# A change to a kernel

A Trainium2 kernel in raw Bass. Each change is traced through the code before it is run; then its result is given, and at the end why.

## The inputs

From the reference program:

~~~python
D_MODEL = 1024
BATCH = 1
SEQ = 512
DEPTH = 2
GRID_W = 64
CTX_LEN = 256
NORM_EPS = 1e-6
NA_HEADS = 8
NA_HEAD_DIM = 64
NA_WIDTH = NA_HEADS * NA_HEAD_DIM
NA_MAX_ROWS = 8
NA_COLS = 16
HY_WIDTH = D_MODEL - NA_WIDTH
HY_ORDER = 2
HY_SHORT = 3
HY_EMB = 33
HY_BANDS = (HY_EMB - 1) // 2
HY_FFN = 64
HY_MIN_DECAY = math.log(1e-2) / 1.5
HY_MAX_DECAY = math.log(1e-2) / 0.3
EVEN_IN = 3 * NA_WIDTH + (HY_ORDER + 1) * HY_WIDTH
RW_HEAD = 64
RW_HEADS = D_MODEL // RW_HEAD
RW_DECAY_LORA = 64
RW_AAA_LORA = 64
RW_GATE_LORA = 160
RW_GN_EPS = 64e-5
FFN_HIDDEN = -(-8 * D_MODEL // (3 * 256)) * 256
N_EVEN = (DEPTH + 1) // 2
N_ODD = DEPTH // 2
kernel_name = 'hybrid_natten_hyena_rwkv7_dit'
~~~

The reference program's inputs, by name, type and shape:

~~~text
x: float32 [1, 512, 1024]
c: float32 [1, 1024]
ctx: float32 [1, 256, 1024]
c_ctx: float32 [1024]
mod_w: float32 [2, 1024, 6144]
mod_b: float32 [2, 6144]
norm_g: float32 [2, 4, 1024]
ffn_w1: float32 [2, 1024, 2816]
ffn_w3: float32 [2, 1024, 2816]
ffn_w2: float32 [2, 2816, 1024]
mix_w_in: float32 [1, 1024, 3072]
mix_w_out: float32 [1, 1024, 1024]
na_rpb: float32 [1, 8, 15, 31]
hy_short_w: float32 [1, 3, 1536]
hy_short_b: float32 [1, 1536]
hy_pos_w1: float32 [1, 33, 64]
hy_pos_b1: float32 [1, 64]
hy_pos_w2: float32 [1, 64, 64]
hy_pos_b2: float32 [1, 64]
hy_pos_w3: float32 [1, 64, 2048]
hy_sin_freq: float32 [1, 64]
hy_skip: float32 [1, 2, 512]
rw_mu: float32 [1, 6, 1024]
rw_w_rkv: float32 [1, 3, 1024, 1024]
rw_w_o: float32 [1, 1024, 1024]
rw_w0: float32 [1, 2, 1024]
rw_w1: float32 [1, 2, 1024, 64]
rw_w2: float32 [1, 2, 64, 1024]
rw_a0: float32 [1, 2, 1024]
rw_a1: float32 [1, 2, 1024, 64]
rw_a2: float32 [1, 2, 64, 1024]
rw_g1: float32 [1, 1024, 160]
rw_g2: float32 [1, 160, 1024]
rw_k_k: float32 [1, 1024]
rw_k_a: float32 [1, 1024]
rw_r_k: float32 [1, 2, 16, 64]
rw_ln_w: float32 [1, 1024]
rw_ln_b: float32 [1, 1024]
~~~

## The kernel

This version passes the check below. Parts that the changes do not touch are left out, as marked.

~~~python
import concourse.bass as bass
from concourse import mybir
from contextlib import ExitStack
import numpy as np
import math
F32 = mybir.dt.float32
F32R = mybir.dt.float32r
ALU = mybir.AluOpType
ACT = mybir.ActivationFunctionType
AX_X = mybir.AxisListType.X
D = 1024
L = 512
C = 256
T = L + C
CT = D // 128
F = 2816
FT = F // 128
HALF = T // 2
GRID = 64
ROWS = L // GRID
WIN = 16
NH = 8
HW = 512
# ... lines 24 to 27 left out
CH = 64
# ... lines 29 to 33 left out
SLOTS = 4
SLOT_K = 11
HP = T + 3
# ... lines 37 to 61 left out
    lo, hi = math.log(1e-2) / 1.5, math.log(1e-2) / 0.3
# ... lines 63 to 78 left out
def hybrid_dit_kernel(nc, a, out):
    ctx = ExitStack()
    with ctx:
        def sb(name, shape, dt=F32):
            return ctx.enter_context(nc.sbuf_tensor(name, shape, dt))
        def sem(name):
            return ctx.enter_context(nc.semaphore(name))
        PS = ctx.enter_context(nc.psum_tensor("PS", [128, 8, 512], F32))
# ... lines 87 to 99 stand in the diff
        Hpad = Hraw[:, :].rearrange("p (c t) -> p c t", c=CT)
        Y = sb("Y", [128, CT, T])
        Yf = Y[:, :, :].rearrange("p c t -> p (c t)")
        P = sb("P", [128, 24, T])
        Pf = P[:, :, :].rearrange("p c t -> p (c t)")
        WR = sb("WR", [128, SLOTS, SLOT_K, 128])
        WRf = WR[:, :, :, :].rearrange("p s k m -> p (s k m)")
        TMPN = 9624
        TMP = sb("TMP", [128, TMPN])
# ... lines 109 to 115 left out
        EXTRA = sb("extra", [128, 2304])
        def carve(base, sizes):
            views, at = [], 0
            for n in sizes:
                views.append(base[:, at:at + n])
                at += n
            assert at <= base.shape[1], (at, base.shape)
            return views
        def col(k):
            return PC[:, k:k + 1]
# ... lines 126 to 128 left out
        SW_COL, SB_COL, SKIP_COL, MU_COL = (PBASE[2] + x for x in (0, 36, 48, 56))
        W0_COL, A0_COL, KK_COL, KA_COL, RK_COL, LNW_COL, LNB_COL = (PBASE[3] + x for x in (0, 16, 32, 40, 48, 64, 72))
        def halves(bank, n=T):
            if n == T:
                return PS[:, bank:bank + 2, 0:HALF]
            return PS[:, bank, 0:n]
        def as_halves(ap, n=T):
            return ap.rearrange("p (h t) -> p h t", h=2) if n == T else ap
# ... lines 137 to 150 left out
        w_full = [sem(f"w_full{s}") for s in range(SLOTS)]
        slots_used = sem("slots_used")
# ... lines 153 to 164 left out
        SQ, ROOT, SCL, GATE, _ = carve(TMP, [2 * T, T, 2 * T, 2 * T, 0])
        SQ = SQ.rearrange("p (s t) -> p s t", s=2)
        SCL = SCL.rearrange("p (s t) -> p s t", s=2)
        GATE = GATE.rearrange("p (s t) -> p s t", s=2)
        class Dense:
            def __init__(self, name, kind, groups, base, w, rhs, dest, n=T, lo=None):
                self.lo = lo
                self.kind, self.groups, self.base, self.w, self.rhs, self.dest, self.n = \
                    kind, groups, base, w, rhs, dest, n
                self.units = 4 if kind == "plain" else 2
                self.unit_free = sem(name + "_banks_free")
                self.done = groups * self.units + self.units
        def tile_of_weights(w, m, k0, k1):
            return w[bass.ds(m, 1), :, k0:k1, :].rearrange("a p k c -> (a p) k c")
        def dense_load(sp, d, first=False):
            def group(i, wait):
                for s in range(SLOTS):
                    if wait:
                        sp.wait_ge(slots_used, 4 * (d.base - 1) + 4 * i + s + 1)
                    if d.kind == "plain":
                        sp.dma_start(WR[:, s, 0:CT, :], tile_of_weights(d.w, 4 * i + s, 0, CT))\
                          .then_inc(w_full[s], 16)
                    elif d.kind == "gate":
                        sp.dma_start(WR[:, s, 0:CT, :], tile_of_weights(d.w[s % 2], 2 * i + s // 2, 0, CT))\
                          .then_inc(w_full[s], 16)
                    else:
                        k0 = SLOT_K * (s % 2)
                        sp.dma_start(WR[:, s, :, :], tile_of_weights(d.w, 2 * i + s // 2, k0, k0 + SLOT_K))\
                          .then_inc(w_full[s], 16)
            if first:
                group(0, False)
            with sp.Fori(1 if first else 0, d.groups) as i:
                group(i, True)
        H_R = HR[:, 0:CT * T].rearrange("p (c t) -> p c t", c=CT)
        WH = TMPR[:, 7 * T:7 * T + SLOTS * 1024].rearrange("p (s k m) -> p s k m", s=SLOTS, m=128)
        weights_hi = sem("weights_hi")
        weights_split = sem("weights_split")
        input_hi = sem("input_hi")
        input_split = sem("input_split")
        def split_weights_pool(pool, d, before):
            with pool.Fori(0, d.groups) as i:
                for s in range(SLOTS):
                    pool.wait_ge(w_full[s], 16 * (i + d.base + 1))
# ... lines 208 to 221 stand in the diff
                        w_hi, w_lo = WH[:, s, k, :], WRR[:, s, k, :]
                        for p, (w, x) in enumerate(((w_hi, d.rhs(k)), (w_hi, d.lo(k)), (w_lo, d.rhs(k)))):
                            for h0, h1, b in (((0, HALF, 0), (HALF, T, 1)) if d.n == T else ((0, L, 0),)):
                                last = nc.tensor.matmul(PS[:, 2 * s + b, 0:h1 - h0], w, x[:, h0:h1],
                                                        start=k + p == 0, stop=k == CT - 1 and p == 2)
                    last.then_inc(slots_used, 1)
        def dense_pe(pe, d, ready=None):
            with pe.Fori(0, d.groups) as i:
                for s in range(SLOTS):
                    u = s if d.kind == "plain" else s // 2
                    bank = 2 * s if d.kind != "long" else 4 * u
                    begins = d.kind != "long" or s % 2 == 0
                    ends = d.kind != "long" or s % 2 == 1
                    if d.kind == "plain" or s % 2 == 0:
                        pe.wait_ge(d.unit_free, d.units * i + u + 1)
                    pe.wait_ge(w_full[s], 16 * (i + d.base + 1))
                    k0, kn = (SLOT_K * (s % 2), SLOT_K) if d.kind == "long" else (0, CT)
                    for k in range(kn):
                        if ready and s == 0:
                            pe.wait_ge(ready[0], ready[1] + k + 1)
                        for h0, h1, b in (((0, HALF, 0), (HALF, T, 1)) if d.n == T else ((0, L, 0),)):
                            last = nc.tensor.matmul(
                                PS[:, bank + b, 0:h1 - h0], WR[:, s, k, :], d.rhs(k0 + k)[:, h0:h1],
                                start=begins and k == 0, stop=ends and k == kn - 1)
                    last.then_inc(slots_used, 1)
        def dense_evict_act(act, d):
            if d.kind != "gate":
                act.sem_inc(d.unit_free, d.units)
            with act.Fori(0, d.groups) as i:
                for u in range(d.units):
                    last_slot = u if d.kind == "plain" else (2 * u if d.kind == "gate" else 2 * u + 1)
                    bank = 2 * u if d.kind == "plain" else 4 * u
                    act.wait_ge(slots_used, 4 * d.base + 4 * i + last_slot + 1)
                    if d.kind == "gate":
                        nc.scalar.activation(as_halves(GATE[:, u, 0:d.n], d.n), halves(bank, d.n), ACT.Silu)\
                          .then_inc(silu_ready, 1)
                    else:
                        act.wait_ge(consts_in, CONST_DMAS)
                        dst = d.dest[:, bass.ds(d.units * i + u, 1), 0:d.n].rearrange("p a t -> p (a t)")
                        nc.scalar.activation(as_halves(dst, d.n), halves(bank, d.n), ACT.Copy)\
                          .then_inc(d.unit_free, 1)
        def gate_evict_dve(v, d, silu_base):
            v.sem_inc(d.unit_free, d.units)
            with v.Fori(0, d.groups) as i:
                for u in range(2):
                    v.wait_ge(slots_used, 4 * d.base + 4 * i + 2 * u + 2)
                    v.wait_ge(silu_ready, silu_base + 2 * i + u + 1)
                    dst = d.dest[:, bass.ds(2 * i + u, 1), 0:d.n].rearrange("p a t -> p (a t)")
# ... lines 270 to 275 stand in the diff
                if t >= 2 or q > 0:
                    act.wait_ge(sq_used, q * CT + t - 1)
                nc.scalar.activation(SQ[:, t % 2, 0:n], src(t), ACT.Square).then_inc(sq_ready, 1)
            act.wait_ge(sq_used, q * CT + CT)
            nc.scalar.activation(as_halves(ROOT[:, 0:n], n), halves(0, n), ACT.Sqrt, bias=small[:, 0:1])\
              .then_inc(root_ready, 1)
# ... lines 282 to 289 left out
        def norm_scale_dve(v, q, src, n, residual=None, split=None, gains=0, between=None):
            def lower(t):
                hi, raw, lo, before = split
                v.wait_ge(input_hi, before + t + 1)
                nc.vector.tensor_tensor(lo(t), raw(t), hi(t).bitcast(F32), ALU.subtract).then_inc(input_split, 1)
# ... lines 295 to 319 left out
        def norm_shift_act(act, q, n, l, k, dest, split=None):
            def upper(t):
                hi, raw, _, before = split
                act.wait_ge(normed, NORMED_BASE[q] + t + 1)
                nc.scalar.activation(hi(t), raw(t), ACT.Copy).then_inc(input_hi, 1)
            for t in range(CT):
# ... lines 326 to 328 left out
                for s0, s1, w in segs(n):
                    j = (0 if k == 0 else 24) + t
                    last = nc.scalar.activation(dest(t, s0, s1), SCL[:, t % 2, s0:s1], ACT.Identity,
                                                bias=modT[:, l, j, w:w + 1], scale=DER[:, l, k, w, t:t + 1])
                last.then_inc(normed, 1)
# ... lines 334 to 339 stand in the diff
            def start(self, i):
                assert i is None or self.k in (0, self.per), (self.k, self.per)
                self.turn, self.k = i * self.per, 0
            def link(self, ins):
                self.k += 1
                ins.then_inc(self.s, 1)
# ... lines 346 to 350 left out
        KEYCOL = (0, 8, 24, 32)
        SC, PT, ST = carve(WRf, [4 * L, 4 * L, 32])
        SC = SC.rearrange("p (s t) -> p s t", s=4)
        PT = PT.rearrange("p (s k q) -> p s k q", s=4, k=4)
        ST = ST.rearrange("p (s x) -> p s x", s=4)
        VT, _ = carve(Yf, [2 * 10 * 128, 0])
        VT = VT.rearrange("p (b k c) -> p b k c", b=2, k=10)
# ... lines 358 to 475 left out
            def out(u):
                act.wait_ge(pv_done, u + 1)
                src = PS[:, 6, 0:128]
                h = H[:, u // 6, :]
                if latent(u):
                    src, dst = src.rearrange("p (r c) -> p r c", c=16), by_column(h, u)
                else:
                    dst = queries(h, u)
                nc.scalar.activation(dst, src, ACT.Copy)\
                  .then_inc(attn_out, 1)
# ... lines 486 to 591 left out
        AB = AB.rearrange("p (a k w) -> p a k w", a=2, k=4)
# ... lines 593 to 938 left out
        def output_act(act):
            for k in range(4):
                for h in range(2):
                    act.wait_ge(out_T, 2 * k + h + 1)
                    nc.scalar.activation(Yf[:, 1024 * k + 512 * h:1024 * k + 512 * h + 512],
                                         PS[:, 2 * (k % 3) + 2 + h, :], ACT.Copy).then_inc(out_sb, 1)
# ... lines 945 to 949 left out
        Hf = lambda t, s0, s1: H[:, t, s0:s1]
        inproj = Dense("inproj", "plain", 6, 0, a["mix_w_in"], lambda k: H_R[:, k, :], P,
                       lo=lambda k: YR[:, k, :])
# ... lines 953 to 967 stand in the diff
        xx_ready = sem("xx_ready")
# ... lines 969 to 977 stand in the diff
                     (1, WR[:, 1, 0:CT, 0:GR], g1[:, :, 128:GLORA], w_full[1])]
            for s, name in ((2, "rw_w1"), (3, "rw_a1")):
                for e in range(2):
                    parts.append((s, WR[:, s, 0:CT, 64 * e:64 * e + 64],
                                  a[name][0, e].rearrange("(k p) r -> p k r", p=128), (w_full[s], back_in)[e]))
            for s, dst, src, signal in parts:
# ... lines 984 to 990 stand in the diff
                    pe.wait_ge(back_in, 32)
                for k in range(CT):
                    pe.wait_ge(mix_ready, 8 * max(s - 1, 0) + k + 1)
                    for h0, h1, b in (((0, HALF, 0), (HALF, T, 1)) if n == T else ((0, L, 0),)):
                        last = nc.tensor.matmul(PS[0:m, 2 * s + b, 0:h1 - h0], WR[:, s, k, 0:m], x[:, k, h0:h1],
                                                start=k == 0, stop=k == CT - 1)
                last.then_inc(slots_used, 1)
        def mixes_act(act):
            u = 4 * LORA
            act.wait_ge(slots_used, u + 1)
            nc.scalar.activation(GH, PS[:, 0, 0:L], ACT.Tanh, scale=0.5).then_inc(lora_hid, 1)
            act.wait_ge(slots_used, u + 2)
            nc.scalar.activation(GH2[0:GR, :], PS[0:GR, 2, 0:L], ACT.Tanh, scale=0.5).then_inc(lora_hid, 1)
            act.wait_ge(slots_used, u + 3)
            nc.scalar.activation(as_halves(TH), halves(4), ACT.Tanh).then_inc(lora_hid, 1)
            act.wait_ge(slots_used, u + 4)
            nc.scalar.activation(as_halves(AH), halves(6), ACT.Copy).then_inc(lora_hid, 1)
        def mixes_dve(v):
            v.wait_ge(pads_set, 3)
            for t in range(CT):
                v.wait_ge(normed, NORMED_BASE[4] + t + 1)
                for s0, s1, _ in segs():
                    ins = nc.vector.tensor_tensor(XX[:, t, s0:s1], padded(t, s0, s1, -1), padded(t, s0, s1, 1), ALU.add)
                ins.then_inc(xx_ready, 1)
                v.wait_ge(xx_ready, 2 * t + 1)
                for s0, s1, _ in segs():
                    ins = nc.vector.scalar_tensor_tensor(XX[:, t, s0:s1], XX[:, t, s0:s1], 0.5, padded(t, s0, s1),
# ... lines 1018 to 1038 stand in the diff
        NX = NCH
        BK = 16
        NBLK = NX * 2 * (TC // BK)
# ... lines 1042 to 1052 stand in the diff
        ENDS = ENDS.rearrange("p (b e x) -> p b e x", b=2, e=2)
        RT = RT.rearrange("p (b e t) -> p b e t", b=2, e=2)
        ACC = ACC.rearrange("p (b t) -> p b t", b=2)
        AM = AM.rearrange("p (b e h j t) -> p b e h j t", b=2, e=2, h=2, j=6)
        KM, WI, OBV, BVT = (x.rearrange("p (e h j t) -> p e h j t", e=2, h=2, j=6) for x in (KM, WI, OBV, BVT))
        CD = CD.rearrange("p (e h w j t) -> p e h w j t", e=2, h=2, w=2, j=4)
        VTT = VTT.rearrange("p (j c) -> p j c", j=6)
        TOKB, TOKK, KINT = (x.rearrange("p (e j c) -> p e j c", e=2, j=6) for x in (TOKB, TOKK, KINT))
        XY = XY.rearrange("p (a h j t) -> p a h j t", a=4, h=2, j=6)
        MT, NE = (x.rearrange("p (e w j t) -> p e w j t", e=2, w=2, j=6) for x in (MT, NE))
        RSTEP = RSTEP.rearrange("p (w e j t) -> p w e j t", w=2, e=2, j=4)
        MK = MK.rearrange("p (e a t) -> p e a t", e=2, a=2)
        LV = LV.rearrange("p (l d t) -> p l d t", l=2, d=2)
        OKT = WI
        BLK, YB, PROD, XB = (x[0:NBLK, :] for x in (BLK, YB, PROD, XB))
        PW0, PA0, PKK, PKA, PRK, PLW, PLB = 0, 2, 4, 5, 6, 8, 9
        x_keep = nc.dram_tensor("x_keep", (128, CT, L), F32, kind="Internal").ap()
        vkr_dram = nc.dram_tensor("vkr_dram", (3, CT, 128, T), F32, kind="Internal").ap()
        blk_dram = nc.dram_tensor("blk_dram", (2, NX, 2, 4, BK, BK), F32, kind="Internal").ap()
# ... lines 1072 to 1078 stand in the diff
        lora2_in = sem("lora2_in")
        gate2_in = sem("gate2_in")
# ... lines 1081 to 1087 left out
        dve_done = sem("dve_done")
# ... lines 1089 to 1093 left out
        class Marks(dict):
            def __init__(self, eng_sem, order):
                super().__init__()
                self.sem, self.made = eng_sem, 0
                for it in range(-2, CT):
                    for ahead, names in order:
                        if 0 <= it + ahead < CT:
                            for name in names.split():
                                self[name, it + ahead] = len(self) + 1
# ... lines 1103 to 1114 left out
        DV = Marks(dve_done, (
            (0, "w16_0 w16_1"), (1, "scan_0"), (0, "x16_0 y16_0 x16_1 y16_1"),
            (1, "kin_0 first_0 ends_0 rt_0 rate_0"), (0, "w32_0 w32_1"), (1, "ba_0 bt_0 scan_1"), (0, "y32_0 y32_1"),
            (1, "kd_0 acc_0 kt_0 mA_0 kin_1 first_1 ends_1 rt_1 rate_1 ba_1 bt_1"), (0, "m_0 m_1"), (1, "mA_1"),
            (0, "n_0 n_1 r"), (1, "kd_1 acc_1 kt_1 accr"),
            (0, "st0_1 st1_1 bonus st0_2 st1_2"), (1, "mK_0"), (0, "st0_3 st1_3"), (1, "mCD_0"), (0, "st0_4 st1_4"),
# ... lines 1121 to 1141 left out
            return c + l if e == 0 else c[::-1] + l[::-1]
        ROUNDS = [(it, it + 1, it + 2) for it in range(-2, CT)]
# ... lines 1144 to 1166 stand in the diff
            w2, a2 = (a[name][0].rearrange("e r (c d) -> c (e r) d", d=128) for name in ("rw_w2", "rw_a2"))
            g2, g2s = (a["rw_g2"][0, r0:r1, :].rearrange("r (c d) -> c r d", d=128) for r0, r1 in ((0, 128), (128, GLORA)))
            for i, n, c in ROUNDS:
                if here(c):
                    if c:
                        sp.wait_ge(pe_done, PEM["l11", n])
                    sp.dma_start(W2S, w2[c]).then_inc(lora2_in, 16)
                    sp.dma_start(A2S, a2[c]).then_inc(lora2_in, 16)
                    if c:
                        sp.wait_ge(dve_done, DV["accr", n])
                    sp.dma_start(KDIR, vkr_dram[1, c]).then_inc(keys_in, 16)
                    sp.dma_start(RDIR, vkr_dram[2, c, :, 0:L]).then_inc(keys_in, 16)
                if here(n):
                    sp.wait_ge(dve_done, DV["mA_1", n])
                    blocks = AM[:, n % 2].rearrange("p e h j t -> p (e h j) t")
                    for p in range(2):
                        for b in range(4):
                            at = 64 * p + BK * b
# ... lines 1185 to 1494 left out
        def scan_act(act):
# ... lines 1496 to 1511 left out
            for i, n, c in ROUNDS:
# ... lines 1513 to 1544 left out
                if here(c):
                    act.wait_ge(pe_done, PEM["kk", c])
# ... lines 1547 to 1549 left out
                if here(i):
                    act.wait_ge(dve_done, DV["cen", i])
# ... lines 1552 to 1557 left out
                if here(i):
                    act.wait_ge(pe_done, PEM["var", i])
                    AC.done(nc.scalar.activation(FIN, PS[:, 3, 0:L], ACT.Sqrt, scale=1.0 / CH, bias=small[:, 3:4]),
                            "groot", i)
        def scan_dve(v):
            v.wait_ge(gains_ready, NMOD)
            nc.vector.tensor_scalar(PC[:, W0_COL:W0_COL + 32], PC[:, W0_COL:W0_COL + 32], 0.5, None, ALU.mult)\
# ... lines 1565 to 1571 stand in the diff
                return PS[:, b:b + 2, 0:HALF].rearrange("p h (j t) -> p h j t", t=TC)
            def masked(b, mask):
                return mask.unsqueeze(1).broadcast_to([128, 2, 6, TC])
# ... lines 1575 to 1638 left out
            for i, n, c in ROUNDS:
# ... lines 1640 to 1720 left out
                if here(i):
# ... lines 1722 to 1724 left out
                    DV.done(nc.vector.scalar_tensor_tensor(YS, YS, pcol(PLW, i), FIN, ALU.mult, ALU.mult), "f1", i)
                    after("f1", i)
                    DV.done(nc.vector.scalar_tensor_tensor(YS, YS, pcol(PLB, i), EB, ALU.add, ALU.add), "f2", i)
# ... lines 1728 to 1743 stand in the diff
            inputs_sp(sp)
            inproj_sp(sp)
            attn_sp(sp)
# ... lines 1747 to 1759 stand in the diff
            norm_pe(pe, 0, T, lambda e: e.wait_ge(consts_in, CONST_DMAS))
            mod_early_pe(pe)
# ... lines 1762 to 1766 left out
            hyena_pe(pe)
            pe.wait_ge(z_done, 16)
# ... lines 1769 to 1797 stand in the diff
        def _(act):
            inputs_act(act)
            act.wait_ge(consts_set, 3)
            norm_squares_act(act, 0, lambda t: X[:, t, :], T, lambda e, t: e.wait_ge(x_in[t // 4], 16))
# ... lines 1802 to 1808 left out
            dense_evict_act(act, outproj)
            norm_squares_act(act, 1, lambda t: Y[:, t, :], T, lambda e, t: e.wait_ge(outproj.unit_free, outproj.done))
            norm_squares_act(act, 2, lambda t: X[:, t, :], T, lambda e, t: e.wait_ge(x_updated, t + 1))
# ... lines 1812 to 1846 stand in the diff
            inputs_dve(v)
            norm_scale_dve(v, 0, lambda t: X[:, t, :], T, split=SPLIT[0], between=lambda: mod_cols_dve(v, 0))
# ... lines 1849 to 1851 left out
            mlp_dve(v, chain)
            hyena_dve(v, chain)
# ... lines 1854 to 1867 stand in the diff
        "hy_sin_freq", "hy_skip", "rw_mu", "rw_w_rkv", "rw_w_o", "rw_w0", "rw_w1", "rw_w2", "rw_a0", "rw_a1",
        "rw_a2", "rw_g1", "rw_g2", "rw_k_k", "rw_k_a", "rw_r_k", "rw_ln_w", "rw_ln_b"]
PARAMS = ("c", "c_ctx", "norm_g", "mod_b", "hy_short_w", "hy_short_b", "hy_skip", "rw_mu", "rw_w0", "rw_a0", "rw_k_k",
          "rw_k_a", "rw_r_k", "rw_ln_w", "rw_ln_b")
def neighbourhood_bias(rpb):
    row, col = np.arange(ROWS), np.arange(GRID).reshape(4, 16)
    key = np.array([0, 8, 24, 32])[:, None] + np.arange(32)
    first = np.clip(col - WIN // 2, 0, GRID - WIN)[:, :, None]
    inside = (key[:, None] >= first) & (key[:, None] < first + WIN)
    at = np.where(inside, key[:, None] - col[:, :, None] + WIN - 1, 2 * WIN - 1)
    down = row[None, :] - row[:, None] + ROWS - 1
    padded = np.pad(rpb, ((0, 0), (0, 0), (0, 1)), constant_values=-1e30)
    table = padded[:, down[None, :, None, None, :, None], at.reshape(4, 1, 16, 4, 1, 8)]
    return table.reshape(NH // 2, 2, 4, 128, 256).transpose(0, 3, 1, 2, 4).reshape(NH // 2, 128, 2048)
def layouts(x):
    tiles = lambda w: w.reshape(*w.shape[:-2], w.shape[-2] // 128, 128, w.shape[-1] // 128, 128)
    out = {name: v for name, v in x.items() if name not in PARAMS + ("x", "ctx")}
    out["params"] = np.concatenate([x[name].reshape(-1, 128) for name in PARAMS]).T
# ... lines 1886 to 1892 stand in the diff
    out["rw_w_rkv"] = tiles(x["rw_w_rkv"][0]).transpose(0, 3, 2, 1, 4)
# ... lines 1894 to 1910 left out
~~~

## The check

Each version is built for the chip and then run in the instruction-level simulator with its race detector on. The run must end, and the outputs must be finite and agree with the reference within bounds. A version can fail by a data race, a semaphore race, a deadlock, NaN or inf, wrong values, a read of memory that it has not written, or a refusal by the build. The simulator fills memory that was never written with NaN and refuses most reads of bytes that still belong to an earlier tile.

## Change 1, to the kernel above

~~~diff
--- before.py
+++ after.py
@@ -87,13 +87,13 @@
         NROWS = (80, 96, 104, 80)
         PBASE = (0, 80, 176, 280)
         with ExitStack() as places:
-            _, HR, YR, _, WRR, TMPR = (places.enter_context(nc.sbuf_tensor(name, shape, F32R)) for name, shape in (
+            XR, HR, YR, PR, WRR, TMPR = (places.enter_context(nc.sbuf_tensor(name, shape, F32R)) for name, shape in (
                 ("X_r", [128, CT, T]), ("H_r", [128, CT * HP]), ("Y_r", [128, CT, T]), ("P_r", [128, 24, T]),
                 ("WR_r", [128, SLOTS, SLOT_K, 128]), ("TMP_r", [128, 9624])))
         with ExitStack() as places:
             ARENA = [places.enter_context(nc.sbuf_tensor(name, [128, n], F32)) for name, n in (
-                ("scan_front", CT * T + CT * HP), ("scan_out", CT * L), ("scan_tokens", 20 * T),
-                ("scan_back", 22 * T), ("scan_hidden", 2 * T + 2 * L), ("scan_small", 9624 - CT * T - 2 * T - 2 * L))]
+                ("scan_front", CT * T + CT * HP), ("scan_out", CT * L), ("scan_tokens", 16 * T),
+                ("scan_back", 18 * T), ("scan_hidden", 2 * T + 2 * L), ("scan_small", 9624 - 2 * T - 2 * L))]
         X = sb("X", [128, CT, T])
         Hraw = sb("Hraw", [128, CT * HP])
         H = Hraw[:, 0:CT * T].rearrange("p (c t) -> p c t", c=CT)
@@ -208,14 +208,22 @@
                     pool.sem_inc(passed, 1)
                     raw, hi, lo = WR[:, s, 0:CT, :], WH[:, s], WRR[:, s, 0:CT, :]
                     nc.gpsimd.tensor_copy(hi, raw).then_inc(weights_hi, 1)
-                    pool.wait_ge(weights_hi, 4 * before + 4 * i + s + 1)
+                    pool.wait_ge(weights_hi, before + 4 * i + s + 1)
                     nc.gpsimd.tensor_tensor(lo, raw, hi.bitcast(F32), ALU.subtract).then_inc(weights_split, 1)
+        def split_slots_pool(pool, base, slots, before):
+            for t in range(slots):
+                s = t % SLOTS
+                pool.wait_ge(w_full[s], 16 * (base + t // SLOTS + 1))
+                raw, hi, lo = WR[:, s, 0:CT, :], WH[:, s], WRR[:, s, 0:CT, :]
+                nc.gpsimd.tensor_copy(hi, raw).then_inc(weights_hi, 1)
+                pool.wait_ge(weights_hi, before + t + 1)
+                nc.gpsimd.tensor_tensor(lo, raw, hi.bitcast(F32), ALU.subtract).then_inc(weights_split, 1)
         def split_dense_pe(pe, d, before, tiles_before):
             with pe.Fori(0, d.groups) as i:
                 for s in range(SLOTS):
                     if d.kind == "plain" or s % 2 == 0:
                         pe.wait_ge(d.unit_free, d.units * i + (s if d.kind == "plain" else s // 2) + 1)
-                    pe.wait_ge(weights_split, 4 * before + 4 * i + s + 1)
+                    pe.wait_ge(weights_split, before + 4 * i + s + 1)
                     for k in range(CT):
                         if s == 0:
                             pe.wait_ge(input_split, tiles_before + k + 1)
@@ -270,6 +278,7 @@
                     nc.vector.tensor_tensor(as_halves(dst, d.n), as_halves(GATE[:, u, 0:d.n], d.n),
                                             halves(4 * u + 2, d.n), ALU.mult).then_inc(d.unit_free, 1)
         silu_ready = sem("silu_ready")
+        SPLITS = {"gate0": 24, "down0": 68, "value": 90, "mixout": 114, "gate1": 122, "down1": 166}
         def norm_squares_act(act, q, src, n, ready):
             for t in range(CT):
                 ready(act, t)
@@ -334,6 +343,73 @@
             if split:
                 upper(CT - 1)
         NORMED_BASE = {0: 0, 2: 8, 4: 16, 6: 24}
+        hid_hi = sem("hid_hi")
+        hid_split = sem("hid_split")
+        down_mm = sem("down_mm")
+        down_evicted = sem("down_evicted")
+        class Down:
+            def __init__(self, base, w, gate, parts, dest, ring, before, n=T):
+                self.base, self.w, self.gate, self.parts, self.dest, self.n = base, w, gate, parts, dest, n
+                self.tiles = CT // parts
+                self.per_slot = 1024 // (128 * self.tiles)
+                self.part_slots = FT // parts
+                self.hi, self.lo = (ring[:, 4 * n * x:4 * n * x + 4 * n].rearrange("p (s t) -> p s t", s=4) for x in (0, 1))
+                self.split_before, self.mm_before, self.out_before = before
+        def down_sp(sp, d):
+            for t in range(FT):
+                sp.wait_ge(slots_used, 4 * (d.base - 1) + t + 1)
+                sp.dma_start(WR[:, t % SLOTS, 0:CT, :].rearrange("p k m -> p (k m)"), d.w[t]).then_inc(w_full[t % SLOTS], 16)
+            for s in range(2, SLOTS):
+                sp.wait_ge(w_full[s], 16 * (d.base + FT // SLOTS))
+                sp.sem_inc(w_full[s], 16)
+        def down_pe(pe, d, before):
+            for t in range(FT):
+                part, first = t // d.part_slots, t % d.part_slots * d.per_slot
+                hi, lo = (x[:, t % SLOTS].rearrange("p k m -> p (k m)") for x in (WH, WRR[:, :, 0:CT, :]))
+                pe.wait_ge(weights_split, before + t + 1)
+                for kk in range(d.per_slot):
+                    k = first + kk
+                    q = FT * part + k
+                    pe.wait_ge(hid_split, d.split_before + q + 1)
+                    for m in range(d.tiles):
+                        at = 128 * (d.tiles * kk + m)
+                        if part and k == 0:
+                            pe.wait_ge(down_evicted, d.out_before + m + 1)
+                        for p, (w, x) in enumerate(((hi, d.hi), (hi, d.lo), (lo, d.hi))):
+                            for h0, h1, b in (((0, HALF, 0), (HALF, T, 1)) if d.n == T else ((0, L, 0),)):
+                                bank = 2 * m + b if d.n == T else m
+                                last = nc.tensor.matmul(PS[:, bank, 0:h1 - h0], w[:, at:at + 128], x[:, q % 4, h0:h1],
+                                                        start=k + p == 0, stop=k == FT - 1 and p == 2)
+                        if k == FT - 1 and m < d.tiles - 1:
+                            last.then_inc(down_mm, 1)
+                last.then_inc(slots_used, 1)
+            pe.wait_ge(slots_used, 4 * d.base + FT)
+            pe.sem_inc(slots_used, 2)
+        def down_act(act, d):
+            def out(m):
+                part, at = m // d.tiles, m % d.tiles
+                if at < d.tiles - 1:
+                    act.wait_ge(down_mm, d.mm_before + part * (d.tiles - 1) + at + 1)
+                else:
+                    act.wait_ge(slots_used, 4 * d.base + d.part_slots * (part + 1))
+                nc.scalar.activation(as_halves(d.dest[:, m, 0:d.n], d.n), halves(2 * at if d.n == T else at, d.n), ACT.Copy)                  .then_inc(down_evicted, 1)
+            for q in range(d.parts * FT):
+                if q < 4:
+                    act.wait_ge(slots_used, 4 * d.base)
+                else:
+                    act.wait_ge(slots_used, 4 * d.base + (q - 4) // d.per_slot + 1)
+                if q < FT:
+                    act.wait_ge(d.gate.unit_free, d.gate.units + q + 1)
+                if q >= FT + 2 and q % FT - 2 < d.tiles:
+                    out(q - FT - 2)
+                nc.scalar.activation(d.hi[:, q % 4, :], P[:, q % FT, 0:d.n], ACT.Copy).then_inc(hid_hi, 1)
+            for m in range(CT - d.tiles, CT):
+                out(m)
+        def down_dve(v, d):
+            for q in range(d.parts * FT):
+                v.wait_ge(hid_hi, d.split_before + q + 1)
+                nc.vector.tensor_tensor(d.lo[:, q % 4, :], P[:, q % FT, 0:d.n], d.hi[:, q % 4, :].bitcast(F32),
+                                        ALU.subtract).then_inc(hid_split, 1)
         class Chain:
             def __init__(self, eng, s, per=0):
                 self.eng, self.s, self.per, self.k, self.turn = eng, s, per, 0, 0
@@ -953,15 +1029,15 @@
         outproj = Dense("outproj", "plain", 2, 6, a["mix_w_out"], lambda k: H[:, k, :], Y)
         gate0 = Dense("gate0", "gate", 11, 8, (a["ffn_w1"][0], a["ffn_w3"][0]), lambda k: H_R[:, k, :], P,
                       lo=lambda k: YR[:, k, :])
-        down0 = Dense("down0", "long", 4, 19, a["ffn_w2"][0], lambda k: P[:, k, :], Y)
+        down0 = Down(19, a["down0"], gate0, 2, Y, HR, (0, 0, 0))
         def padded(t, s0, s1, shift=0):
             at = s0 + (1 if s0 < L else 2) + shift
             return Hpad[:, t, at:at + s1 - s0]
         XX = Y
-        MIX = (P[:, 16:24, :], TMP[:, 0:CT * T].rearrange("p (c t) -> p c t", c=CT))
-        TH, AH, GH, GH2 = carve(TMP[:, CT * T:TMPN], [T, T, L, L])
+        TH, AH, GH, GH2, RAW = carve(TMP, [T, T, L, L, 2 * T])
+        RAW = RAW.rearrange("p (s t) -> p s t", s=2)
         MIXES = (5, 1, 4, 3, 2, 0)
-        LORA = 23
+        LORA = 25
         GR = GLORA - 128
         pads_set = sem("pads_set")
         back_in = sem("back_in")
@@ -969,9 +1045,53 @@
         mix_ready = sem("mix_ready")
         lora_hid = sem("lora_hid")
         gate_hid = sem("gate_hid")
-        value = Dense("value", "plain", 2, 24, a["rw_w_rkv"][2], lambda k: MIX[1][:, k, :], P[:, 8:16, :])
-        key = Dense("key", "plain", 2, 26, a["rw_w_rkv"][1], lambda k: MIX[0][:, k, :], P[:, 0:8, :])
-        recept = Dense("recept", "plain", 2, 28, a["rw_w_rkv"][0], lambda k: MIX[1][:, k, :], P[:, 16:24, :], L)
+        class Projection:
+            def __init__(self, n, hi, lo, at):
+                self.n, self.hi, self.lo, self.at = n, hi, lo, at
+        WIDE = (P[:, 0:8, :], P[:, 8:16, :])
+        value = Projection(T, PR[:, 16:24, :], XR, 0)
+        value.base = LORA + 1
+        key = Projection(T, PR[:, 0:8, :], PR[:, 8:16, :], CT)
+        recept = Projection(L, PR[:, 16:24, :], XR, 2 * CT)
+        PROJECTIONS = [(w, d, m) for w, d in enumerate((value, key, recept)) for m in range(CT)]
+        KEEP = EXTRA[:, 0:3 * T].rearrange("p (s t) -> p s t", s=3)
+        mix_raw = sem("mix_raw")
+        kept_tile = sem("kept_tile")
+        kept_out = [sem(f"kept_out{s}") for s in range(3)]
+        SPLIT_MIX = 2 * CT
+        def projections_pe(pe):
+            for t, (w, d, m) in enumerate(PROJECTIONS):
+                if t >= SLOTS:
+                    pe.wait_ge(kept_tile, t - SLOTS + 1)
+                pe.wait_ge(weights_split, SPLITS["value"] + t + 1)
+                for k in range(CT):
+                    if m == 0:
+                        pe.wait_ge(input_split, SPLIT_MIX + d.at + k + 1)
+                    w_hi, w_lo = WH[:, t % SLOTS, k, :], WRR[:, t % SLOTS, k, :]
+                    for p, (wt, x) in enumerate(((w_hi, d.hi), (w_hi, d.lo), (w_lo, d.hi))):
+                        for h0, h1, b in (((0, HALF, 0), (HALF, T, 1)) if d.n == T else ((0, L, 0),)):
+                            last = nc.tensor.matmul(PS[:, 2 * (t % SLOTS) + b, 0:h1 - h0], wt, x[:, k, h0:h1],
+                                                    start=k + p == 0, stop=k == CT - 1 and p == 2)
+                last.then_inc(slots_used, 1)
+            pe.wait_ge(kept_tile, len(PROJECTIONS))
+        def projections_act(act):
+            def upper(d, k):
+                act.wait_ge(mix_raw, d.at + k + 1)
+                if d is key and k == 0:
+                    act.wait_ge(slots_used, 4 * (LORA + 1))
+                if d is recept and k == 0:
+                    act.wait_ge(slots_used, 4 * value.base + CT)
+                nc.scalar.activation(d.hi[:, k, 0:d.n], RAW[:, (d.at + k) % 2, 0:d.n], ACT.Copy).then_inc(input_hi, 1)
+            for k in range(CT):
+                upper(value, k)
+            for t, (w, d, m) in enumerate(PROJECTIONS):
+                if w < 2:
+                    upper((key, recept)[w], m)
+                act.wait_ge(slots_used, 4 * value.base + t + 1)
+                if t >= 3:
+                    act.wait_ge(kept_out[t % 3], 16 * (t // 3))
+                nc.scalar.activation(as_halves(KEEP[:, t % 3, 0:d.n], d.n), halves(2 * (t % SLOTS), d.n), ACT.Copy)\
+                  .then_inc(kept_tile, 1)
         def mixes_sp(sp):
             g1 = a["rw_g1"][0].rearrange("(k p) r -> p k r", p=128)
             parts = [(0, WR[:, 0, 0:CT, :], g1[:, :, 0:128], w_full[0]),
@@ -984,7 +1104,7 @@
                 sp.wait_ge(slots_used, 4 * (LORA - 1) + s + 1)
                 sp.dma_start(dst, src).then_inc(signal, 16)
         def mixes_pe(pe):
-            jobs = ((0, MIX[0], 128, L), (1, MIX[0], GR, L), (2, MIX[1], 128, T), (3, MIX[0], 128, T))
+            jobs = ((0, WIDE[0], 128, L), (1, WIDE[0], GR, L), (2, WIDE[1], 128, T), (3, WIDE[0], 128, T))
             for s, x, m, n in jobs:
                 pe.wait_ge(w_full[s], 16 * (LORA + 1))
                 if s >= 2:
@@ -1018,21 +1138,32 @@
                                                          ALU.mult, ALU.subtract)
                 ins.then_inc(xx_ready, 1)
             v.wait_ge(xx_ready, 2 * CT)
-            used = {2: 4 * LORA + 2, 3: 4 * LORA + 3, 4: 4 * LORA + 4, 5: 4 * value.base + 8}
             for n, mu in enumerate(MIXES):
-                if n in used:
-                    v.wait_ge(slots_used, used[n])
+                d = (None, None, None, value, key, recept)[n]
                 if n == 2:
+                    v.wait_ge(slots_used, 4 * LORA + 2)
                     v.wait_ge(lora_hid, 2)
                     nc.vector.tensor_scalar(GH, GH, 0.5, 0.5, ALU.mult, ALU.add).then_inc(gate_hid, 1)
                     nc.vector.tensor_scalar(GH2[0:GR, :], GH2[0:GR, :], 0.5, 0.5, ALU.mult, ALU.add)\
                       .then_inc(gate_hid, 1)
+                if d is value:
+                    v.wait_ge(x_kept, 16)
+                elif d is key:
+                    v.wait_ge(slots_used, 4 * (LORA + 1))
+                elif d is recept:
+                    v.wait_ge(slots_used, 4 * value.base + CT)
                 for t in range(CT):
+                    if d and d.at + t >= 2:
+                        v.wait_ge(input_split, SPLIT_MIX + d.at + t - 1)
+                    dst = RAW[:, t % 2] if d else WIDE[n % 2][:, t]
                     for s0, s1, _ in segs(L if mu in (0, 5) else T):
-                        ins = nc.vector.scalar_tensor_tensor(MIX[n % 2][:, t, s0:s1], XX[:, t, s0:s1],
-                                                             col(MU_COL + 8 * mu + t), padded(t, s0, s1),
-                                                             ALU.mult, ALU.add)
-                    ins.then_inc(mix_ready, 1)
+                        ins = nc.vector.scalar_tensor_tensor(dst[:, s0:s1], XX[:, t, s0:s1], col(MU_COL + 8 * mu + t),
+                                                             padded(t, s0, s1), ALU.mult, ALU.add)
+                    ins.then_inc(mix_raw if d else mix_ready, 1)
+                    if d:
+                        v.wait_ge(input_hi, SPLIT_MIX + d.at + t + 1)
+                        nc.vector.tensor_tensor(d.lo[:, t, 0:d.n], dst[:, 0:d.n], d.hi[:, t, 0:d.n].bitcast(F32),
+                                                ALU.subtract).then_inc(input_split, 1)
         TC = 64
         NCH = T // TC
         NLAT = L // TC
@@ -1042,11 +1173,10 @@
         DEC0 = math.exp(-0.5)
         KDIR, RDIR, V0, V1, KK, KS, SG0, SU0, AA0, KT0, SG1, SU1, AA1, KT1, KIN0, KIN1, ENDS, IDENT2, HONES = carve(
             ARENA[0], [T, L, T, T, T, T, T, T, T, T, T, T, T, T, T, T, 48, 64, 128])
-        RT, ACC, AM, KM, CD, VTT, TOKB, TOKK, KINT = carve(
-            ARENA[2], [4 * L, 2 * L, 4 * T, 2 * T, 2 * 2 * L, T, 2 * T, 2 * T, 2 * T])
-        BVT, XY, WI, OBV, MT, NE, RSTEP, YTS, YS, FIN, EB, GTS, BLK, YB, PROD, XB = carve(
-            ARENA[3], [2 * T, 4 * T, 2 * T, 2 * T, 2 * T, 2 * T, 2 * L, L, L, L, L, L, 512, 512, 512, 512])
-        W2S, A2S, G2S, G2S2, LV = carve(ARENA[5], [128, 128, 128, 128, 4 * TC])
+        RT, ACC, AM, KM, CD, VTT, TOKB = carve(ARENA[2], [4 * L, 2 * L, 4 * T, 2 * T, 2 * 2 * L, T, 2 * T])
+        TOKK, KINT, BVT, XY, WI, OBV, MT, NE = carve(ARENA[3], [2 * T, 2 * T, 2 * T, 4 * T, 2 * T, 2 * T, 2 * T, 2 * T])
+        RSTEP, YTS, YS, FIN, EB, GTS, BLK, YB, PROD, XB, W2S, A2S, G2S, G2S2, LV = carve(
+            ARENA[5], [2 * L, L, L, L, L, L, 512, 512, 512, 512, 128, 128, 128, 128, 4 * TC])
         MK, RUN = carve(EXTRA, [4 * TC, T])
         Z = Yf[:, 0:CT * L].rearrange("p (c t) -> p c t", c=CT)
         VD, SG, SU, AA, KT, KIN = (V0, V1), (SG0, SG1), (SU0, SU1), (AA0, AA1), (KT0, KT1), (KIN0, KIN1)
@@ -1072,7 +1202,6 @@
         inv_dram = nc.dram_tensor("inv_dram", (4, NX, 2, 4, BK, BK), F32, kind="Internal").ap()
         x_kept = sem("x_kept")
         x_back = sem("x_back")
-        vkr_out = sem("vkr_out")
         scan_in = sem("scan_in")
         keys_in = sem("keys_in")
         v_in = sem("v_in")
@@ -1144,23 +1273,24 @@
         def here(n):
             return 0 <= n < CT
         def projections_sp(sp):
-            tiles = [(w, d, m) for w, d in enumerate((value, key, recept)) for m in range(CT)]
-            def keep(w, d, m):
-                sp.wait_ge(d.unit_free, d.units + m + 1)
-                sp.dma_start(vkr_dram[w, m, :, 0:d.n], d.dest[:, m, 0:d.n]).then_inc(vkr_out, 16)
-            for t, (w, d, m) in enumerate(tiles):
-                sp.wait_ge(slots_used, 4 * (value.base - 1) + t + 1)
-                sp.dma_start(WR[:, t % SLOTS, 0:CT, :], d.w[m]).then_inc(w_full[t % SLOTS], 16)
-                if t >= 6:
-                    keep(*tiles[t - 6])
-            for t in range(len(tiles) - 6, len(tiles)):
-                keep(*tiles[t])
-        def scan_sp(sp):
+            def keep(t):
+                w, d, m = PROJECTIONS[t]
+                sp.wait_ge(kept_tile, t + 1)
+                sp.dma_start(vkr_dram[w, m, :, 0:d.n], KEEP[:, t % 3, 0:d.n]).then_inc(kept_out[t % 3], 16)
             sp.wait_ge(normed, NORMED_BASE[4] + CT)
             sp.dma_start(x_keep, X[:, :, 0:L]).then_inc(x_kept, 16)
+            for t, (w, d, m) in enumerate(PROJECTIONS):
+                sp.wait_ge(slots_used, 4 * (value.base - 1) + t + 1)
+                sp.dma_start(WR[:, t % SLOTS, 0:CT, :], a["rw_w_rkv"][2 - w, m]).then_inc(w_full[t % SLOTS], 16)
+                if t >= 6:
+                    keep(t - 6)
+            for t in range(len(PROJECTIONS) - 6, len(PROJECTIONS)):
+                keep(t)
+        def scan_sp(sp):
             sp.wait_ge(x_kept, 16)
-            sp.wait_ge(vkr_out, 16 * 24)
-            sp.wait_ge(slots_used, 4 * recept.base + 8)
+            for s in range(3):
+                sp.wait_ge(kept_out[s], 16 * CT)
+            sp.wait_ge(slots_used, 4 * value.base + 3 * CT)
             for dst, src in ((HONES, a["headones"]), (IDENT2, a["ident2"]), (MK, a["grammask"]), (LV, a["levelmask"]),
                              (RUN, a["run"])):
                 sp.dma_start(dst, src).then_inc(scan_in, 16)
@@ -1565,7 +1695,6 @@
               .then_inc(cols_halved, 1)
             v.wait_ge(scan_in, 16 * 5)
             v.wait_ge(x_kept, 16)
-            v.wait_ge(recept.unit_free, recept.done)
             def after(name, n):
                 v.wait_ge(dve_done, DV[name, n])
             def banked(b):
@@ -1728,16 +1857,18 @@
                     after("f2", i)
                     DV.done(nc.vector.tensor_tensor(Z[:, i, :], YS, GTS, ALU.mult), "z", i)
         inproj.done = IN_TILES
-        mixout = Dense("mixout", "plain", 2, 30, a["rw_w_o"], lambda k: Z[:, k, :], H, L)
-        gate1 = Dense("gate1", "gate", 11, 32, (a["ffn_w1"][1], a["ffn_w3"][1]), lambda k: YR[:, k, 0:L], P, L,
+        ZH, ZL = PR[:, 0:CT, 0:L], PR[:, CT:2 * CT, 0:L]
+        SPLIT_MIXOUT, SPLIT_GATE1 = 2 * CT + 3 * CT, 2 * CT + 4 * CT
+        mixout = Dense("mixout", "plain", 2, 32, a["rw_w_o"], lambda k: ZH[:, k, :], H, L, lo=lambda k: ZL[:, k, :])
+        gate1 = Dense("gate1", "gate", 11, 34, (a["ffn_w1"][1], a["ffn_w3"][1]), lambda k: YR[:, k, 0:L], P, L,
                       lo=lambda k: H_R[:, k, 0:L])
-        down1 = Dense("down1", "long", 4, 43, a["ffn_w2"][1], lambda k: P[:, k, 0:L], H, L)
+        down1 = Down(45, a["down1"], gate1, 1, H, YR[:, :, :].rearrange("p c t -> p (c t)"), (2 * FT, 2 * (CT // 2 - 1), CT), L)
         Yt = lambda t: Y[:, t, :]
         Xt = lambda t: X[:, t, :]
         Xl = lambda t: X[:, t, 0:L]
         Hl = lambda t: H[:, t, 0:L]
         SPLIT = {0: (inproj.rhs, Yt, inproj.lo, 0), 2: (gate0.rhs, Yt, gate0.lo, CT),
-                 6: (gate1.rhs, Hl, gate1.lo, 2 * CT)}
+                 6: (gate1.rhs, Hl, gate1.lo, SPLIT_GATE1)}
         block = ctx.enter_context(nc.Block())
         @block.sync
         def _(sp):
@@ -1747,13 +1878,13 @@
             hyena_sp(sp)
             dense_load(sp, outproj)
             dense_load(sp, gate0)
-            dense_load(sp, down0)
+            down_sp(sp, down0)
             mixes_sp(sp)
             projections_sp(sp)
             scan_sp(sp)
             dense_load(sp, mixout)
             dense_load(sp, gate1)
-            dense_load(sp, down1)
+            down_sp(sp, down1)
             output_sp(sp)
         @block.tensor
         def _(pe):
@@ -1769,29 +1900,24 @@
             dense_pe(pe, outproj)
             norm_pe(pe, 1, T, lambda e: None)
             norm_pe(pe, 2, T, lambda e: None)
-            split_dense_pe(pe, gate0, inproj.groups, CT)
+            split_dense_pe(pe, gate0, SPLITS["gate0"], CT)
             pe.wait_ge(gate0.unit_free, gate0.done)
-            dense_pe(pe, down0)
+            down_pe(pe, down0, SPLITS["down0"])
             norm_pe(pe, 3, T, lambda e: None)
             norm_pe(pe, 4, T, lambda e: None)
             mixes_pe(pe)
             pe.wait_ge(lora_hid, 4)
-            dense_pe(pe, value, (mix_ready, 24))
-            pe.wait_ge(value.unit_free, value.done)
-            dense_pe(pe, key, (mix_ready, 32))
-            pe.wait_ge(key.unit_free, key.done)
-            dense_pe(pe, recept, (mix_ready, 40))
-            pe.wait_ge(recept.unit_free, recept.done)
+            projections_pe(pe)
             pe.wait_ge(scan_in, 16 * 5)
             pe.wait_ge(gate_hid, 2)
             scan_pe(pe)
             pe.wait_ge(dve_done, DV["z", CT - 1])
-            dense_pe(pe, mixout)
+            split_dense_pe(pe, mixout, SPLITS["mixout"], SPLIT_MIXOUT)
             norm_pe(pe, 5, L, lambda e: None)
             norm_pe(pe, 6, L, lambda e: None)
-            split_dense_pe(pe, gate1, inproj.groups + gate0.groups, 2 * CT)
+            split_dense_pe(pe, gate1, SPLITS["gate1"], SPLIT_GATE1)
             pe.wait_ge(gate1.unit_free, gate1.done)
-            dense_pe(pe, down1)
+            down_pe(pe, down1, SPLITS["down1"])
             norm_pe(pe, 7, L, lambda e: None)
             output_pe(pe, 32)
         @block.scalar
@@ -1812,35 +1938,40 @@
             act.wait_ge(gains_ready, 3)
             norm_shift_act(act, 2, T, 0, 2, lambda t, s0, s1: Y[:, t, s0:s1], SPLIT[2])
             dense_evict_act(act, gate0)
-            dense_evict_act(act, down0)
-            norm_squares_act(act, 3, lambda t: Y[:, t, :], T, lambda e, t: e.wait_ge(down0.unit_free, down0.done))
+            down_act(act, down0)
+            norm_squares_act(act, 3, lambda t: Y[:, t, :], T, lambda e, t: e.wait_ge(down_evicted, t + 1))
             norm_squares_act(act, 4, Xt, T, lambda e, t: e.wait_ge(x_updated, 8 + t + 1))
             act.wait_ge(gains_ready, 4)
             norm_shift_act(act, 4, T, 1, 0, padded)
             mixes_act(act)
-            dense_evict_act(act, value)
-            dense_evict_act(act, key)
-            dense_evict_act(act, recept)
+            projections_act(act)
             scan_act(act)
+            for k in range(CT):
+                act.wait_ge(dve_done, DV["z", CT - 1])
+                nc.scalar.activation(ZH[:, k, :], Z[:, k, :], ACT.Copy).then_inc(input_hi, 1)
             dense_evict_act(act, mixout)
             norm_squares_act(act, 5, Hl, L, lambda e, t: e.wait_ge(mixout.unit_free, mixout.done))
             norm_squares_act(act, 6, Xl, L, lambda e, t: e.wait_ge(x_updated, 16 + t + 1))
             act.wait_ge(gains_ready, 6)
             norm_shift_act(act, 6, L, 1, 2, lambda t, s0, s1: H[:, t, s0:s1], SPLIT[6])
             dense_evict_act(act, gate1)
-            dense_evict_act(act, down1)
-            norm_squares_act(act, 7, Hl, L, lambda e, t: e.wait_ge(down1.unit_free, down1.done))
+            down_act(act, down1)
+            norm_squares_act(act, 7, Hl, L, lambda e, t: e.wait_ge(down_evicted, CT + t + 1))
             output_act(act)
         @block.gpsimd
         def _(pool):
             split_weights_pool(pool, inproj, 0)
             attn_pool(pool)
-            split_weights_pool(pool, gate0, inproj.groups)
-            pool.wait_ge(slots_used, 4 * down0.base)
+            split_weights_pool(pool, gate0, SPLITS["gate0"])
+            split_slots_pool(pool, down0.base, FT, SPLITS["down0"])
+            pool.wait_ge(slots_used, 4 * down0.base + FT)
             for at in (0, L + 1, T + 2):
                 nc.gpsimd.memset(Hpad[:, :, at:at + 1], 0.0).then_inc(pads_set, 1)
+            split_slots_pool(pool, value.base, 24, SPLITS["value"])
             scan_pool(pool)
-            split_weights_pool(pool, gate1, inproj.groups + gate0.groups)
+            split_weights_pool(pool, mixout, SPLITS["mixout"])
+            split_weights_pool(pool, gate1, SPLITS["gate1"])
+            split_slots_pool(pool, down1.base, FT, SPLITS["down1"])
         @block.vector
         def _(v):
             chain = Chain(v, dve_step)
@@ -1854,14 +1985,20 @@
             norm_scale_dve(v, 1, lambda t: Y[:, t, :], T, residual=(0, 1), gains=2)
             norm_scale_dve(v, 2, lambda t: X[:, t, :], T, split=SPLIT[2])
             gate_evict_dve(v, gate0, 0)
+            down_dve(v, down0)
             norm_scale_dve(v, 3, Yt, T, residual=(0, 3), gains=3)
             norm_scale_dve(v, 4, Xt, T)
             mixes_dve(v)
             scan_dve(v)
+            for k in range(CT):
+                v.wait_ge(input_hi, SPLIT_MIXOUT + k + 1)
+                nc.vector.tensor_tensor(ZL[:, k, :], Z[:, k, :], ZH[:, k, :].bitcast(F32), ALU.subtract)\
+                  .then_inc(input_split, 1)
             v.wait_ge(x_back, 16)
             norm_scale_dve(v, 5, Hl, L, residual=(1, 1), gains=5)
             norm_scale_dve(v, 6, Xl, L, split=SPLIT[6])
             gate_evict_dve(v, gate1, 22)
+            down_dve(v, down1)
             norm_scale_dve(v, 7, Hl, L, residual=(1, 3), gains=6)
 _INS = ["x", "c", "ctx", "c_ctx", "mod_w", "mod_b", "norm_g", "ffn_w1", "ffn_w3", "ffn_w2", "mix_w_in", "mix_w_out",
         "na_rpb", "hy_short_w", "hy_short_b", "hy_pos_w1", "hy_pos_b1", "hy_pos_w2", "hy_pos_b2", "hy_pos_w3",
@@ -1886,7 +2023,10 @@
     out["tokens"] = np.concatenate([x["x"][0], x["ctx"][0]]).T.reshape(CT, 128, T).transpose(1, 0, 2)
     out["bias"] = neighbourhood_bias(out.pop("na_rpb")[0])
     out["mod_w"] = x["mod_w"].reshape(2, CT, 128, 3, 2048).transpose(0, 3, 1, 2, 4).reshape(6, CT, 128, 2048)
-    for name in ("ffn_w1", "ffn_w3", "ffn_w2"):
+    w2 = out.pop("ffn_w2")
+    out["down0"] = w2[0].reshape(11, 2, 128, 2, 512).transpose(3, 0, 2, 1, 4).reshape(FT, 128, 1024)
+    out["down1"] = w2[1].reshape(FT, 128, 1024)
+    for name in ("ffn_w1", "ffn_w3"):
         out[name] = tiles(x[name]).transpose(0, 3, 2, 1, 4)
     for name in ("mix_w_in", "mix_w_out", "rw_w_o"):
         out[name] = tiles(x[name][0]).transpose(2, 1, 0, 3)
~~~

### Trace

1. The diff, hunk by hunk.
 - Views: XR and PR (F32R) are named. ARENA becomes 16T tokens, 18T back, 9624 - 2T - 2L small.
 - Weight splits: `before` now counts slots instead of groups. `split_slots_pool` is added, and SPLITS holds the bases.
 - `Down`, `down_sp`, `down_pe`, `down_act`, `down_dve` replace the "long" Dense. They use a 4-slot hi/lo ring in HR (down0) or YR (down1), PSUM banks 0-7, and semaphores hid_hi, hid_split, down_mm, down_evicted, slots_used, w_full.
 - Mixes: TH, AH, GH, GH2, RAW move to the start of TMP, and LORA becomes 25.
 - Projections: value, key, recept run split from PR and XR. Results go through KEEP in EXTRA, with kept_tile and kept_out.
 - Scan carves move, and vkr_out goes.
 - mixout is split with ZH and ZL in PR. Bases become 32, 34, 45.
 - Engine programs call the new functions. `layouts` makes down0 and down1.

2. Arena. Do the scan views still lie over the named tensors as intended? In floats, X and Hraw are 6144 + 6168 = 12312, Y ends at 18456, P at 36888, WR at 42520, TMP at 52144. The arena runs 12312, 16408, 28696, 42520, 45080, 52144. So scan_back ends where WR ends, and scan_hidden covers exactly TH, AH, GH, GH2. The carves need 10L + 9T = 12032 of 12288, 18T = 13824 of 13824, and 6400 of 7064. They fit, and SBUF use does not grow.

3. Split counters. inproj makes 24 slots, gate0 44, down0 22, the projections 24, mixout 8, gate1 44. The running bases 24, 68, 90, 114, 122, 166 are those in SPLITS, so the waits on weights_hi and weights_split agree with the order of the pool program.

4. slots_used and w_full around down0, base 19. Earlier groups give 4·(6 + 2 + 11) = 76 on slots_used.
 - `down_sp` at t = 0 waits for 72 + 1 = 73, gate0's last use of slot 0. At t = 4 it waits for 77, tile 0 done. At t = 21 it waits for 94, tile 17 done, the same slot 1.
 - Slots 0 and 1 get six loads, slots 2 and 3 five; `sp.sem_inc(w_full[s], 16)` evens them to 16·25.
 - `down_pe` ends at 76 + 22 = 98 and adds 2, giving 100 = 4·25. That matches LORA = 25.
 The counts close, provided the loop runs to its end.

5. Ring memory for down0. hi and lo are HR[0:4T] and HR[4T:8T], 6144 of 6168 floats. Could ACT overwrite gate0's input in H_R? For q < 4 it does `act.wait_ge(slots_used, 4 * d.base)`, that is 76, after every gate0 matmul. P tile q is guarded by `d.gate.unit_free, d.gate.units + q + 1`. DVE writes lo only after hid_hi, so it inherits the ring wait. PE waits for gate0.done = 24 before touching PSUM, so GATE's readers have left the banks. No race here.

6. PE loop for down0: parts = 2, tiles = 4, per_slot = 1024 // 512 = 2, part_slots = 11.
 - t = 0: part 0, k = 0 and 1, q = 0 and 1, banks 0-7 across m = 0..3.
 - t = 10: first = 20, k = 20 and 21. At k = 21, m = 0, 1, 2 increment down_mm. m = 3 carries the tile's slots_used increment, which reaches 87.
 - t = 11: part 1, first = 0. At kk = 0, k = 0 and q = 22. Each m meets `if part and k == 0: pe.wait_ge(down_evicted, d.out_before + m + 1)`, so the waits are 1, 2, 3, 4. All four stand inside tile 11, whose increment to 88 follows kk = 1.
 So tile 11 finishes only after four evictions.

7. ACT loop for down0. Does it make four evictions before it needs tile 11? For q ≥ 4 its first wait is `4 * d.base + (q - 4) // d.per_slot + 1`. After it comes `if q >= FT + 2 and q % FT - 2 < d.tiles: out(q - FT - 2)`, and then the write of ring slot q % 4.
 - q = 4: waits for 77, tile 0. It closes, because q = 0 and 1 are already in the ring.
 - q = 22 and 23: wait for 76 + 10 = 86, tile 9. No eviction yet; they fill slots 2 and 3.
 - q = 24: waits for 76 + 11 = 87, tile 10. Then out(0): down_mm ≥ 1 holds, and down_evicted becomes 1. Slot 0 is filled.
 - q = 25: waits for 76 + 21 // 2 + 1 = 87. Then out(1), and down_evicted becomes 2. Slot 1 is filled.
 - q = 26: waits for 76 + 22 // 2 + 1 = 88. out(2) stands after this wait.
 At this point PE is in tile 11 at m = 2, waiting for down_evicted ≥ 3, with slots_used at 87.

8. Can anything else break that cycle? The printed increments of down_evicted are only those in `out`, which only ACT runs. The next increment of slots_used is tile 11's own last matmul, and the `pe.sem_inc(slots_used, 2)` comes after the whole loop. `out` itself would pass: down_mm is already 3. The wait at q = 26 is also needed as it stands for the ring, since slot 2 holds q = 22, which tile 11 is reading. TensorE matmuls start in program order, as the Trainium skill's TensorE page states, and the wait sits in PE's own stream, so PE cannot skip m = 2. ACT waits for tile 11, and tile 11 waits for out(2), which comes after ACT's wait. This holds on every schedule.

9. down1. With one part, `part` is always 0 and no PE wait on down_evicted arises. `q >= FT + 2` never holds for q ≤ 21, and the final loop evicts m = 0..7. Its bases 44, 6 and 8 match the totals meant for down0 (44 splits, 2·3 down_mm, 8 evictions). This phase has no such cycle.

10. Projections, briefly. KEEP is 3T = 2304 floats, exactly EXTRA. Each kept_out reaches 16·8, and scan_sp waits for all three before loading MK and RUN over them. PE waits for kept_tile before reusing a bank pair. 4·26 + 24 = 128 = 4·32 matches mixout's base. The two-slot RAW ring waits for input_split of the tile two back. These close on the printed lines.

11. mixout's split writes WH, TMP columns 5376 to 9471, over part of EB and all of GTS. The order depends on the end of scan_sp before the mixout loads; those lines are left out, so nothing is concluded. It lies after the stop in any case.

12. Weighing. Operands use legal memories, the views fit, and no race is shown before down0. The first fault met is the cycle in down0's second half: ACT at q = 26 needs slots_used 88, while PE needs down_evicted 3 to produce it. It depends on no timing. The run is expected to stop with ACT and PE waiting on each other, and the other engines behind them.

Verdict before the run: it deadlocks (chance of passing: 3 in 100).

### Result

The version deadlocked.

~~~text
DeadlockException: Deadlock detected!
simulate(): machine quiescent with 64 timeline(s) still parked — deadlock:
  core 0 I-16143: parked on SemWait { wait: SyncWait { sync_type: semaphore, id: 121, ant_name: Some("slots_used"), wait_mode: sem_ge_imm, wait_value: Some(88), wait_reg: None }, receive_overhead_ns: 4 }
  core 0 I-17381: parked on SemWait { wait: SyncWait { sync_type: semaphore, id: 120, ant_name: Some("w_full3"), wait_mode: sem_ge_imm, wait_value: Some(368), wait_reg: None }, receive_overhead_ns: 35 }
  core 0 I-19319: parked on SemWait { wait: SyncWait { sync_type: semaphore, id: 139, ant_name: Some("hid_hi"), wait_mode: sem_ge_imm, wait_value: Some(27), wait_reg: None }, receive_overhead_ns: 7 }
[cut]
~~~

## Trying a fix

Steps 6 to 8 found this cycle. `slots_used` 88 fits ACT at q = 26, and SP's load of tile 15; `hid_hi` 27 is DVE at q = 26, `w_full3` 368 Pool at tile 15. PE's line is likely cut. All four evictions must precede q = 26.

~~~diff
--- before.py
+++ after.py
@@ -401,6 +401,7 @@
                 if q < FT:
                     act.wait_ge(d.gate.unit_free, d.gate.units + q + 1)
-                if q >= FT + 2 and q % FT - 2 < d.tiles:
-                    out(q - FT - 2)
+                if q == FT + 2:
+                    for m in range(d.tiles):
+                        out(m)
                 nc.scalar.activation(d.hi[:, q % 4, :], P[:, q % FT, 0:d.n], ACT.Copy).then_inc(hid_hi, 1)
             for m in range(CT - d.tiles, CT):
~~~

At q = 24 ACT waits for 87, evicts m = 0 to 3 and raises `down_evicted` to 4 before its wait for 88. Tile 11 already has q = 22 and 23, so it can finish. Four evictions remain for the last loop, and no total changes. The main risk is hidden later: Pool's mixout split writes `WH` over `EB` and `GTS`, and its order after the scan rests on left-out lines. The cycle should go; the later phases are less certain. Chance of passing: 73 in 100.

The patched version passed the check.

The run confirms that the cycle is gone and that the later phases, with the `WH` order the forecast doubted, run clean in the simulator; the patched version was not run on a chip. The patch cures the fault. It gives up the interleaving of part 0's evictions with ring writes: q = 24 now follows all four. Calling `out(q - FT)` at q = 22 to 25 would keep one eviction per q by the printed waits, untested.

## Why change 1 failed

The deciding rule comes from the code: two engines that wait in program order stop for good when each wait needs an increment that stands behind the other's wait. No timing enters.

Before the change, `dense_evict_act` waited for finished units and for the constants (`consts_in`), and `dense_pe` read the hidden tiles straight from `P`. ScalarE had no ring to refill in this phase, so no refill wait could stand ahead of an eviction.

A chip would hang too: the Trainium skill's page on debugging hangs lists semaphore waits that cannot be satisfied as a cause.

The trace in hindsight. The forecast of the trace was right. Steps 6 to 8 decided it and hold: four TensorE waits inside tile 11, the ScalarE wait ahead of `out(2)`, and no other printed source of either increment. Step 11 left its order open because lines are left out; the patched version keeps that code and runs clean in the simulator, which closes the doubt for the check only. Steps 9 and 10 concern phases that the failing run did not reach; the patched version did reach them.

To carry over. When a ring refill and a bank eviction are interleaved on one engine, list every eviction that the consumer needs before it can finish a unit of work, and check that all of them precede the refill's wait for that unit's completion.
